# A change to a kernel

A Trainium2 kernel in raw Bass. Each change is traced through the code before it is run; then its result is given, and at the end why.

## The inputs

From the reference program:

~~~python
D_MODEL = 1024
BATCH = 1
SEQ = 256
DEPTH = 2
HEAD_DIM = 64
N_RET = 6
N_NSA = 6
N_KV = 2
HPG = N_NSA // N_KV
N_GM = 4
GM_DIM = 64
RET_W = N_RET * HEAD_DIM
NSA_W = N_NSA * HEAD_DIM
GM_W = N_GM * GM_DIM
MIX_W = RET_W + NSA_W + GM_W
RET_CHUNK = 128
CMP_LEN = 32
CMP_STRIDE = 16
SEL_BLOCK = 64
N_SEL = 16
WINDOW = 512
Q_BLOCK = 128
GM_CHUNK = 128
N_BUCKETS = 32
MAX_DISTANCE = 128
ROPE_THETA = 10000.0
D_FF = -(-8 * D_MODEL // (3 * 256)) * 256
SPLIT_SIZES = (RET_W, RET_W, RET_W, RET_W, NSA_W, 3 * 2 * N_KV * HEAD_DIM, 3 * N_NSA, 2 * GM_W)
IN_W = sum(SPLIT_SIZES)
EPS = 1e-6
BIG = 1e9
NEG = -1e30
N_EVEN = (DEPTH + 1) // 2
N_ODD = DEPTH // 2
HGRN_DIM = D_MODEL // 2
HGRN_HEAD_DIM = 128
HGRN_HEADS = HGRN_DIM // HGRN_HEAD_DIM
HGRN_CHUNK = 64
S5_DIM = D_MODEL - HGRN_DIM
S5_GROUP = 16
S5_GROUPS = S5_DIM // S5_GROUP
S5_STATE = 64
S5_DT_MIN = 1e-3
S5_DT_MAX = 1e-1
EVEN_IN = 4 * HGRN_DIM + S5_DIM
MLA_HEADS = 8
MLA_Q_RANK = 384
MLA_KV_RANK = 256
CONV_W = 3
def setup_inputs(seed=0):
    out = dict(first_inputs(seed))
    for name, value in second_inputs(seed + 1).items():
        if name != "x":
            out[name + "_2"] = value
    return out
def setup_inputs(seed=0):
    import zlib
    import numpy as np
    out = dict(_drawn_inputs(seed))
    spreads = {}
    factors = {'nsa_q_gain': 8.0,
     'nsa_k_gain': 8.0,
     'gm_b': 5.1,
     'norm_mix_g_2': 3.899,
     'norm_ffn_g_2': 3.883,
     'final_norm_g_2': 8.285,
     'hgrn_norm_g_2': 8.0,
     's5_a_re_2': 64.0,
     's5_a_im_2': 47.624,
     's5_log_dt_2': 50.2,
     's5_b_re_2': 64.0,
     's5_b_im_2': 64.0,
     's5_c_re_2': 64.0,
     's5_c_im_2': 64.0,
     's5_b_glu_2': 25.153,
     'mla_q_norm_g_2': 8.0,
     'mla_kv_norm_g_2': 8.0,
     'ffn_conv_b_2': 5.701}
    for name, (base, spread) in spreads.items():
        noise = np.random.default_rng([zlib.crc32(name.encode()), seed]).standard_normal(out[name].shape)
        drawn = base * np.exp(spread * noise) if base else spread * noise
        out[name] = __import__('jax').numpy.asarray(drawn.astype(out[name].dtype))
    for name, factor in factors.items():
        out[name] = (out[name] * factor).astype(out[name].dtype)
    return out
~~~

## The kernel

This version passes the check below. Parts that the changes do not touch are left out, as marked.

~~~python
from contextlib import ExitStack
import numpy as np
import concourse.bass as bass
from concourse import mybir
F32 = mybir.dt.float32
F32R = mybir.dt.float32r
I32 = mybir.dt.int32
ALU = mybir.AluOpType
ACT = mybir.ActivationFunctionType
AX_X = mybir.AxisListType.X
P = 128
T = 256
NT = T // P
D = 1024
KC = D // P
DEPTH = 2
HD = 64
NH = 6
HPG = 3
RET_W = NH * HD
IN_W = 3218
O_RQ, O_RK, O_RV, O_RG = 0, RET_W, 2 * RET_W, 3 * RET_W
O_NQ = 4 * RET_W
O_KV = O_NQ + RET_W
O_NG = O_KV + 768
O_GM = O_NG + 18
GM_W = 256
NCMP = 15
CMP_LEN, CMP_STRIDE = 32, 16
# ... lines 30 to 34 left out
COLS = 512
# ... lines 36 to 53 left out
def shape_constants():
    f = np.float32
    p = np.arange(P)
    ident = np.eye(P, dtype=f)
    triu = (p[:, None] <= p[None, :]).astype(f)
# ... lines 59 to 64 left out
    rope = np.stack([np.cos(ang), np.sin(ang)], 1).astype(f)
    rope = rope.reshape(NT, P, 2, half).transpose(1, 0, 2, 3)
# ... lines 67 to 69 left out
    decay = dec[:, :P, :].transpose(1, 0, 2).astype(f)
# ... lines 71 to 89 left out
        self.own, self.others = {}, {}
    def made(self, sem):
        self.own[sem.name] = self.own.get(sem.name, 0) + 1
        return self.own[sem.name]
    def next(self, sem, n=1):
        self.others[sem.name] = self.others.get(sem.name, 0) + n
        return self.others[sem.name]
# ... lines 97 to 99 left out
    def turn(self):
        return self.free[self.n % len(self.free)], self.n // len(self.free)
    def fill(self, name):
        self.at[name] = self.n
        self.n += 1
        return self.bank(name)
    def bank(self, name):
        return self.t[:, self.at[name] % len(self.full), :]
    def fills(self, name):
        return self.full[self.at[name] % len(self.full)], 1
    def filled(self, name):
        return self.full[self.at[name] % len(self.full)], self.at[name] // len(self.full) + 1
    def frees(self, name):
        return self.free[self.at[name] % len(self.free)], 1
    def freed(self, name):
        return self.free[self.at[name] % len(self.free)], self.at[name] // len(self.free) + 1
class Weights:
# ... lines 117 to 123 left out
    def load(self, name):
        slot = len(self.pieces) % len(self.landed)
        self.count[slot] += 16 * len(self.manifest[name][1])
        self.pieces.append([name, slot, self.count[slot], None])
        return self.landed[slot], self.count[slot]
    def plain(self):
        name, slot = self.pieces[-1][:2]
        return self.raw[:, slot, 0:self.size(name)]
    def release(self, sem, value):
        self.pieces[-1][3] = (sem, value)
# ... lines 134 to 152 left out
def build(nc, a, out):
    ctx = ExitStack()
    with ctx:
# ... lines 156 to 161 left out
        rows = sb("rows", [P, NT, D])
        hTh = sb("hTh", [P, KC, T], F32R)
        hTl = sb("hTl", [P, KC, T], F32R)
        NRAW, NPAIR, PIECE = 3, 3, 2048
        wraw = sb("wraw", [P, NRAW, PIECE])
        wpair = sb("wpair", [P, NPAIR, 2, PIECE], F32R)
        ident = sb("ident", [P, P])
        triu = sb("triu", [P, P])
        tri64 = sb("tri64", [P, HC])
        causal = sb("causal", [P, T])
        rope = sb("rope", [P, NT, 2, HD // 2])
# ... lines 173 to 182 left out
        ss = sb("ss", [P, 64])
        rs = sb("rs", [P, 64])
# ... lines 185 to 200 left out
        c1 = Carve()
        proj = c1("p (t n) -> p t n", NT * IN_W, t=NT)
        decay = c1("p (h n) -> p h n", NH * T, h=NH)
        bias = c1("p (h n) -> p h n", NH * 3 * P, h=NH)
        peT = c1("p (j k) -> p j k", 2 * DEPTH * CMP_LEN, rows=HD, j=2 * DEPTH)
        gains = c1("p (l k d) -> p l k d", DEPTH * 4 * HD, l=DEPTH, k=4)
        gmws = c1("p (l g n) -> p l g n", DEPTH * 4 * P, l=DEPTH, g=4)
        cw2 = c1("p (j n) -> p j n", DEPTH * 2 * HD, rows=HD, j=2 * DEPTH)
# ... lines 209 to 222 stand in the diff
        qn = c1("p (t n) -> p t n", NT * RET_W, t=NT)
        kn = c1("p (t n) -> p t n", NT * 256, t=NT)
        wsT = c1("p (g n) -> p g n", 4 * P, g=4)
        vn = c1("p (t n) -> p t n", NT * GM_W, t=NT)
        h1 = c1("p (j n) -> p j n", 2 * 30, rows=HD, j=2)
        kc = c1(None, 256, rows=16)
        kcn = c1(None, P, rows=16)
        s_c = c1("p (q n) -> p q n", NT * NH * NCMP, q=NT * NH)
        nmax = c1(None, 32)
        lsum = c1("p (t h b) -> p t h b", 36, t=NT, h=NH)
        gate = c1("p (t h b) -> p t h b", 36, t=NT, h=NH)
        osum = qn
        rsq = rows[:, :, RET_W:2 * RET_W]
        free_rows = rows[:].rearrange("p t n -> p (t n)")
        rtmp = [free_rows[:, 0:768], free_rows[:, 768:1536], qk[:, 0:768], qk[:, 768:1536]]
# ... lines 238 to 295 left out
        acc = Banks(accum, [sem(f"acc_full{i}") for i in range(4)], [sem(f"acc_free{i}") for i in range(4)])
        wk = Banks(work, [sem(f"work_full{i}") for i in range(4)], [sem(f"work_free{i}") for i in range(4)])
# ... lines 298 to 300 left out
        def panel(name, w, k, cols):
            c0, c1_ = cols
            n, kc = c1_ - c0, k // P
# ... lines 304 to 316 left out
        IN_COLS = [(c, min(c + COLS, IN_W)) for c in range(0, IN_W, COLS)]
# ... lines 318 to 358 left out
        S = {n: sem(n) for n in names}
        W = Weights(wraw, wpair, [sem(f"raw_in{i}") for i in range(NRAW)], S["w_low"], man)
# ... lines 361 to 364 left out
        def vec(at, n, src, slot=0):
# ... lines 366 to 398 left out
        def _(pe):
            ln, own = Counts(), S["pe_chain"]
            mm = nc.tensor.matmul
            tr = nc.tensor.transpose
# ... lines 403 to 498 left out
            for k, n in enumerate((NVEC, 88, 88)):
                pe.wait_ge(*wk.turn())
                b = wk.fill(("vec", k))
                tr(b[:, 0:n], vraw[0:n, k, :], ident[0:n, 0:n]).then_inc(*wk.fills(("vec", k)))
            pe.wait_ge(*wk.turn())
            b = wk.fill(("pe",))
            tr(b[0:HD, 0:P], peraw, ident[:]).then_inc(*wk.fills(("pe",)))
            pe.wait_ge(*wk.turn())
            b = wk.fill(("line",))
            mm(b[0:NH, :], relb[:], onehot, start=True, stop=True).then_inc(*wk.fills(("line",)))
            for l in range(DEPTH):
                hT_of(("mix", l))
                def in_panel(g):
                    rows_by(("in", l, g), IN_COLS[g][1] - IN_COLS[g][0])
                def ret_score(h):
                    pe.wait_ge(*wk.turn())
                    b = wk.fill(("rs", l, h))
# ... lines 516 to 523 stand in the diff
                        pe.wait_ge(*wk.turn())
                        b = wk.fill(("rT", l, t, k))
                        for q in range(3):
# ... lines 527 to 536 stand in the diff
                    o.append(acc.fill(("ro", l, t)))
                def ret_out(h):
                    pe.wait_ge(*wk.freed(("rs", l, h)))
                    s = sT[:, h % 4, :]
                    e = slice(h * HD, (h + 1) * HD)
                    v = [proj[:, t, O_RV + h * HD:O_RV + (h + 1) * HD] for t in range(NT)]
                    i = mm(o[0][:, e], s[:, 0:P], v[0], start=True, stop=True)
                    if h == NH - 1:
                        i.then_inc(*acc.fills(("ro", l, 0)))
                    mm(o[1][:, e], s[:, P:2 * P], v[0], start=True, stop=False)
                    i = mm(o[1][:, e], s[:, 2 * P:3 * P], v[1], start=False, stop=True)
                    if h == NH - 1:
# ... lines 549 to 608 stand in the diff
                for g in range(4):
# ... lines 610 to 630 stand in the diff
                    t, h = steps[n]
                    g, q = h // HPG, h % HPG
                    r = slice(HD * g, HD * g + HD)
# ... lines 634 to 636 left out
                    for br in range(2):
                        i = mm(b[:, br * T:br * T + K], qTn[r, q, t * P:(t + 1) * P], kTn[r, br, 0:K], start=True, stop=True)
# ... lines 639 to 649 left out
                def weigh(n):
# ... lines 651 to 663 left out
                    for br in range(2):
# ... lines 665 to 668 left out
                        if h == NH - 1:
                            i.then_inc(*acc.fills(("no", l, t, 1 + br)))
# ... lines 671 to 907 left out
        def _(act):
# ... lines 909 to 951 left out
            def ffn(n, tag):
                normed_high(n)
                v = vecs[:, tag - 1, :] if tag >= 2 else None
                for s in range(NSTEP):
# ... lines 956 to 959 left out
                    for f in chunks:
# ... lines 961 to 964 left out
                        if tag < 2:
                            fn(sg[:, f % 4, :], b[:, 0:T], ACT.Silu).then_inc(S["act_silu"], 1)
                        else:
                            fn(sg[:, f % 4, :], b[:, 0:T], ACT.Identity, scale=v[:, 44 + f:45 + f], bias=v[:, 66 + f:67 + f]).then_inc(S["conv_in"], 1)
                    if tag >= 2:
                        for f in chunks:
                            act.wait_ge(S["conv_done"], ln.next(S["conv_done"]))
                            fn(sg[:, f % 4, :], sg[:, f % 4, :], ACT.Silu).then_inc(S["act_silu"], 1)
                    split_high(1)
                    for f in chunks:
# ... lines 975 to 977 left out
                        fn(hidh[:, f % 4, :], sg[:, f % 4, :], ACT.Copy).then_inc(S["hid_high"], 1)
                    if s:
                        split_high(1)
            act.dma_start(ident[:], a["const_ident"]).then_inc(S["ident_in"], 16)
            for dst, src in P1:
                act.dma_start(dst, src, allow_slow_non_contiguous=True).then_inc(S["params_in"], 16)
            for dst, src in TABLES:
                act.dma_start(dst, src, allow_slow_non_contiguous=True).then_inc(S["tables_in"], 16)
# ... lines 986 to 989 left out
            fn(line, b[0:NH, :], ACT.Copy).then_inc(*wk.frees(("line",)))
# ... lines 991 to 995 left out
            for l in range(DEPTH):
                if l:
                    norm()
                normed_high(("mix", l))
                if l == 0:
# ... lines 1001 to 1050 stand in the diff
                    act.wait_ge(S["scores_ready"], ln.next(S["scores_ready"]))
                    for br in range(2):
                        s = probs[n % 4][:, br * T:br * T + K]
                        i = fn(s, s, ACT.Exp, bias=nmax[:, 2 * (n % 4) + br:2 * (n % 4) + br + 1], accum_out=lsum[:, t, h, 1 + br:2 + br])
                    i.then_inc(S["probs_ready"], 1)
                def probsT(n):
# ... lines 1057 to 1065 left out
                    fn(pT[:, n % 3, 0:w], b[:, 0:w], ACT.Copy).then_inc(*wk.frees(("pT", l, n)))
                for n in range(NT * NH + LAG):
                    if n < NT * NH:
                        exps(n)
                    if n == 0:
                        for k in range(3):
                            act.wait_ge(*wk.filled(("pcT", l, k)))
                            b = wk.bank(("pcT", l, k))
                            fn(pcT[0:NCMP, 4 * k:4 * k + 4, :], b[0:NCMP, :].rearrange("p (q n) -> p q n", q=4), ACT.Copy).then_inc(*wk.frees(("pcT", l, k)))
# ... lines 1075 to 1080 left out
                if l == DEPTH - 1:
                    act.wait_ge(S["mixed"], ln.next(S["mixed"], DEPTH))
                    for dst, src in P2:
                        act.dma_start(dst, src, allow_slow_non_contiguous=True).then_inc(S["s5_params_in"], 16)
# ... lines 1085 to 1213 left out
        def _(pool):
# ... lines 1215 to 1233 left out
            def heads(c0, n, width, parts=P):
                pool.wait_ge(S["head_sums"], ln.next(S["head_sums"]))
                inverse_root(parts, c0, n, width, S["head_scale"])
            def s5_tables():
# ... lines 1238 to 1299 left out
                for r, (f1, f2, op) in enumerate(((cr, ci, ALU.subtract), (ci, cr, ALU.add))):
# ... lines 1301 to 1304 left out
                    for g in range(2):
                        p_ = slice(64 * g, 64 * g + 64)
                        to = S["s5_pad"] if r and g else own
                        tt(bpad[r][p_, :, 16 * g:16 * g + 16], bx[0][p_], bx[1][p_], op).then_inc(to, 1)
                        pool.wait_ge(to, ln.made(to))
# ... lines 1310 to 1314 left out
                while n < T:
# ... lines 1316 to 1326 left out
                    to = S["table_done"] if 2 * n == T else own
                    tt(sinT[:, :, n:2 * n], A, B, ALU.add).then_inc(to, 1)
                    pool.wait_ge(to, ln.made(to))
# ... lines 1330 to 1338 left out
                    pool.wait_ge(own, ln.made(own))
                    n *= 2
            pool.wait_ge(S["ident_in"], 16)
# ... lines 1342 to 1350 stand in the diff
            heads(4, 8, 128)
            for q in range(4):
                co, si = cosT[:, 4 * q:4 * q + 4, :], sinT[:, 4 * q:4 * q + 4, :]
# ... lines 1354 to 1369 left out
        def _(dve):
# ... lines 1371 to 1373 left out
            def over(ap, n):
                return ap.unsqueeze(len(ap.shape)).to_broadcast(list(ap.shape) + [n])
            def across(ap, at, n):
                s = list(ap.shape)
                return ap.unsqueeze(at).to_broadcast(s[:at] + [n] + s[at:])
            lows = [0]
            def split_low(n):
                for k in range(lows[0], min(lows[0] + n, len(W.split))):
                    dve.wait_ge(S["w_high"], k + 1)
                    hi, lo = W.pair(k)
                    tt(lo, W.source(k), hi, ALU.subtract).then_inc(S["w_low"], 1)
                    lows[0] = k + 1
# ... lines 1386 to 1452 left out
            def rotate(src, cos, sin, heads, tmp):
                lo, hi = src[:, :, :, 0:32], src[:, :, :, 32:64]
                c, s = across(cos, 2, heads), across(sin, 2, heads)
                tmp = [tmp[k].rearrange("p (t h d) -> p t h d", t=NT, h=heads) for k in range(4)]
                for k, (p_, q_) in enumerate(((lo, c), (hi, s), (hi, c), (lo, s))):
                    tt(tmp[k], p_, q_, ALU.mult).then_inc(own, 1)
                    dve.wait_ge(own, ln.made(own))
                tt(lo, tmp[0], tmp[1], ALU.subtract).then_inc(own, 1)
                dve.wait_ge(own, ln.made(own))
                tt(hi, tmp[2], tmp[3], ALU.add).then_inc(own, 1)
                dve.wait_ge(own, ln.made(own))
            def combine(l, t):
# ... lines 1465 to 1470 left out
                for br in range(3):
                    dve.wait_ge(*acc.filled(("no", l, t, br)))
                    b = acc.bank(("no", l, t, br))[:, 0:RET_W].rearrange("p (h d) -> p h d", d=HD)
                    o = dst if br == 0 else osum[:, t, :].rearrange("p (h d) -> p h d", d=HD)
                    tt(o, b, over(gate[:, t, :, br], HD), ALU.mult).then_inc(*acc.frees(("no", l, t, br)))
                    dve.wait_ge(*acc.freed(("no", l, t, br)))
                    if br:
                        to = S["mixed"] if t and br == 2 else own
                        tt(dst, dst, o, ALU.add).then_inc(to, 1)
                        dve.wait_ge(to, ln.made(to))
            dve.wait_ge(S["x_in"], 16)
            dve.sem_inc(S["x_ready"], NT)
# ... lines 1483 to 1489 left out
            v.tensor_copy(peT[:].rearrange("p j k -> p (j k)"), b[0:HD, 0:P]).then_inc(*wk.frees(("pe",)))
# ... lines 1491 to 1506 left out
            dve.wait_ge(own, ln.made(own))
            tt(lbt[:, 8:12], lbt[:, 8:12], lbt[:, 12:16], ALU.add).then_inc(own, 1)
            dve.wait_ge(own, ln.made(own))
# ... lines 1510 to 1542 stand in the diff
                sq = nsq.rearrange("p (t n) -> p t n", t=NT)
                tt(sq, q3, q3, ALU.mult).then_inc(own, 1)
                dve.wait_ge(own, ln.made(own))
                ssv = ss[:, 4:24].rearrange("p (t n) -> p t n", t=NT)
                v.tensor_reduce(ss[:, 4:16].rearrange("p (t h) -> p t h", t=NT), sq.rearrange("p t (h d) -> p t h d", d=HD), AX_X, ALU.add).then_inc(own, 1)
                dve.wait_ge(own, ln.made(own))
                sk4 = sk.rearrange("p (t b n) -> p t b n", t=NT, b=2)
                for t in range(NT):
                    tt(sk4[:, t], k4[:, t], k4[:, t], ALU.mult).then_inc(own, 1)
# ... lines 1552 to 1563 stand in the diff
                    src = proj[:, t, O_NQ:O_KV].rearrange("p (g q d) -> p g q d", q=HPG, g=2)
                    tt(qv, src, over(rs[:, 4 + t * NH:4 + (t + 1) * NH].rearrange("p (g q) -> p g q", g=2), HD), ALU.mult).then_inc(own, 1)
                    dve.wait_ge(own, ln.made(own))
                    stt(qn[:, t, :].rearrange("p (h d) -> p h d", d=HD), qn[:, t, :].rearrange("p (h d) -> p h d", d=HD), HD ** -0.5,
                                across(gains[:, l, 0, :], 1, NH), ALU.mult, ALU.mult).then_inc(own, 1)
                    dve.wait_ge(own, ln.made(own))
                    kv_ = kn[:, t, :].rearrange("p (b g d) -> p b g d", b=2, g=2)
                    tt(kv_, k4[:, t].rearrange("p b (g d) -> p b g d", g=2),
                               over(rs[:, 16 + 4 * t:20 + 4 * t].rearrange("p (b g) -> p b g", b=2), HD), ALU.mult).then_inc(own, 1)
                    dve.wait_ge(own, ln.made(own))
# ... lines 1574 to 1595 stand in the diff
                dve.wait_ge(*wk.freed(("kc", l)))
                tt(kcn[0:NCMP, :], kc[0:NCMP, 0:P], kc[0:NCMP, 0:P], ALU.mult).then_inc(own, 1)
# ... lines 1598 to 1604 stand in the diff
                tt(kc3, kc3, across(gains[0:NCMP, l, 1, :], 1, 2), ALU.mult).then_inc(S["kc_rows"], 1)
                dve.wait_ge(S["kc_rows"], ln.made(S["kc_rows"]))
                dve.wait_ge(*wk.filled(("kcT", l)))
                b = wk.bank(("kcT", l))
                v.tensor_copy(kTc[:, 0:NCMP], b[:, 0:NCMP]).then_inc(*wk.frees(("kcT", l)))
                if l == 0:
                    dve.wait_ge(S["bias_in"], 16 * NH)
                for g in range(2):
                    dve.wait_ge(*wk.filled(("sc", l, g)))
                    b = wk.bank(("sc", l, g))[:, 0:NT * HPG * 16].rearrange("p (q n) -> p q n", n=16)
                    for t in range(NT):
                        at = (1 - t) * P + CMP_LEN - 1
                        i = tt(s_c[:, t * NH + g * HPG:t * NH + (g + 1) * HPG], b[:, t * HPG:(t + 1) * HPG, 0:NCMP],
                               bias[:, g * HPG:(g + 1) * HPG, at:at + 14 * CMP_STRIDE + 1:CMP_STRIDE], ALU.add)
# ... lines 1619 to 1621 left out
                        else:
                            i.then_inc(*wk.frees(("sc", l, g)))
                            dve.wait_ge(*wk.freed(("sc", l, g)))
                v.tensor_reduce(nmax[:, 8:20], s_c, AX_X, ALU.max).then_inc(own, 1)
# ... lines 1626 to 1637 stand in the diff
                    dve.wait_ge(*wk.filled(("s", l, n)))
                    b = wk.bank(("s", l, n)).rearrange("p (b n) -> p b n", b=2)[:, :, 0:K]
                    if n >= 4:
                        dve.wait_ge(*wk.filled(("pT", l, n - 4)))
                    s = probs[n % 4].rearrange("p (b n) -> p b n", b=2)[:, :, 0:K]
                    tt(s, b, across(bias[:, h, (1 - t) * P:(1 - t) * P + K], 1, 2), ALU.add).then_inc(*wk.frees(("s", l, n)))
                    dve.wait_ge(*wk.freed(("s", l, n)))
                    v.tensor_reduce(nmax[:, 2 * (n % 4):2 * (n % 4) + 2], s, AX_X, ALU.max, negate=True).then_inc(S["scores_ready"], 1)
                    if n == 1:
                        dve.wait_ge(*acc.filled(("gm", l)))
                        g_ = acc.bank(("gm", l)).rearrange("p (g t n) -> p g t n", g=4, t=NT)
                        for g in range(4):
                            dst = rows[:, :, 2 * RET_W + g * HD:2 * RET_W + (g + 1) * HD]
                            i = stt(dst, g_[:, g], vecs[:, 0, V_GMB + 4 * l + g:V_GMB + 4 * l + g + 1], proj[:, :, O_GM + g * HD:O_GM + (g + 1) * HD], ALU.add, ALU.mult)
                            if g < 3:
                                i.then_inc(own, 1)
                                dve.wait_ge(own, ln.made(own))
                            else:
# ... lines 1656 to 1661 stand in the diff
                            tt(r3, r3, over(rs[:, 36 + NH * t_:36 + NH * (t_ + 1)], HD), ALU.mult).then_inc(own, 1)
                            dve.wait_ge(own, ln.made(own))
                        tt(ro, ro, proj[:, :, O_RG:O_NQ], ALU.mult).then_inc(own, 1)
# ... lines 1665 to 1755 left out
            v.tensor_reduce(ss[:, 4:12], kk.rearrange("p t h n -> p (t h) n"), AX_X, ALU.add).then_inc(S["head_sums"], 1)
# ... lines 1757 to 1841 left out
            v.tensor_reduce(ss[:, 4:6], osq[:, :, 0:MQ], AX_X, ALU.add).then_inc(S["head_sums"], 1)
            dve.wait_ge(S["head_sums"], ln.made(S["head_sums"]))
            v.tensor_reduce(ss[:, 6:8], osq[:, :, MQ:MQ + MKV], AX_X, ALU.add).then_inc(S["head_sums"], 1)
# ... lines 1845 to 1852 left out
            for t in range(NT):
                ts(oin[:, t, 0:MQ], oin[:, t, 0:MQ], rs[:, 4 + t:5 + t], None, ALU.mult).then_inc(own, 1)
                dve.wait_ge(own, ln.made(own))
                to = S["odd_rows"] if t else own
# ... lines 1857 to 1945 left out
~~~

## The check

Each version is built for the chip and then run in the instruction-level simulator with its race detector on. The run must end, and the outputs must be finite and agree with the reference within bounds. A version can fail by a data race, a semaphore race, a deadlock, NaN or inf, wrong values, a read of memory that it has not written, or a refusal by the build. The simulator fills memory that was never written with NaN and refuses most reads of bytes that still belong to an earlier tile. The race detector takes semaphore waits and drains, with what follows from them, as order. Queue order serves between TensorE's matmuls and transposes, except in the row-tile case below; on another engine it does not order a compute instruction's write after an earlier compute instruction's read, whatever the distance. It also counts as data races, when nothing orders them, two engines on one PSUM bank and 32-partition quadrant, reads included; two matmuls from different row tiles of one tiling mode into one bank and quadrant; and two Pool instructions in which different Q7 cores both read or both write the same 16 partitions, the cores being counted from each operand's start partition. A wait on an engine's compute instruction covers its earlier compute instructions. Most reads of SBUF or PSUM bytes last written under another tensor's name are refused, padding included.

## Change 1, to the kernel above

~~~diff
--- before.py
+++ after.py
@@ -209,14 +209,15 @@
         qk = c1(None, 6 * T)
         qTr, kTr = (qk[:, k * 3 * T:(k + 1) * 3 * T].rearrange("p (b n) -> p b n", b=3) for k in range(2))
         probs = [qk[:, 0:512], qk[:, 512:1024], proj[:, 0, 0:512], proj[:, 1, 0:512]]
-        qTn = c1("p (b n) -> p b n", 3 * T, b=3)
-        kTn = c1("p (b n) -> p b n", 2 * T, b=2)
+        qkn = c1(None, 5 * T)
+        qTn = qkn[:, 0:3 * T].rearrange("p (b n) -> p b n", b=3)
+        kTn = qkn[:, 3 * T:].rearrange("p (b n) -> p b n", b=2)
+        aT = qkn[0:HD, 0:4 * T].rearrange("p (j g n) -> p j g n", j=2, g=2)
         kTc = c1(None, 16)
         blocks = c1(None, 2 * CMP_LEN * 30)
         blk = blocks[0:HD].rearrange("p (j l n) -> p j l n", j=2, l=CMP_LEN)
         pcT = blocks[0:16, 0:NT * NH * P].rearrange("p (q n) -> p q n", q=NT * NH)
         onehot, line = blocks[0:NBUCKET + 1, 0:LINE], blocks[0:NH, LINE:2 * LINE]
-        aT = proj[0:HD, :, 0:512].rearrange("p j (g n) -> p j g n", g=2)
         turned = c1(None, 1536)
         sT = turned.rearrange("p (b n) -> p b n", b=4)
         pT = turned.rearrange("p (b n) -> p b n", b=3)
@@ -516,8 +517,51 @@
                     r = slice(HD * (h % 2), HD * (h % 2) + HD)
                     mm(b[:, 0:T], kTr[r, h // 2, 0:P], qTr[r, h // 2, :], start=True, stop=True)
                     mm(b[:, T:T + P], kTr[r, h // 2, P:T], qTr[r, h // 2, P:T], start=True, stop=True).then_inc(*wk.fills(("rs", l, h)))
-                for g in range(3):
+                for g in (3, 4, 5):
                     in_panel(g)
+                pe.wait_ge(*acc.freed(("in", l, 4, NT - 1)))
+                for j in range(2):
+                    pe.wait_ge(*wk.turn())
+                    b = wk.fill(("aT", l, j))
+                    for g in range(2):
+                        for t in range(NT):
+                            c = O_KV + j * P + g * HD
+                            i = tr(b[0:HD, (g * NT + t) * P:(g * NT + t + 1) * P], proj[:, t, c:c + HD], ident[:])
+                    i.then_inc(*wk.fills(("aT", l, j)))
+                in_panel(0)
+                pe.wait_ge(S["blocks_ready"], ln.next(S["blocks_ready"]))
+                pe.wait_ge(*wk.turn())
+                b = wk.fill(("h1", l))
+                for j in range(2):
+                    pe.wait_ge(*W.load(("w1", l, j)))
+                    w1 = W.plain()[0:HD].rearrange("p (l h) -> p l h", l=CMP_LEN)
+                    for k in range(CMP_LEN):
+                        i = mm(b[0:HD, j * 32:j * 32 + 30], w1[:, k, :], blk[:, j, k, :], start=(k == 0), stop=(k == CMP_LEN - 1))
+                    W.release(*wk.filled(("h1", l)))
+                i.then_inc(*wk.fills(("h1", l)))
+                in_panel(1)
+                pe.wait_ge(S["nsa_rows"], ln.next(S["nsa_rows"]))
+                for t in range(NT):
+                    pe.wait_ge(*wk.turn())
+                    b = wk.fill(("nqT", l, t))
+                    for q in range(3):
+                        i = tr(b[:, q * P:(q + 1) * P], qn[:, t, q * P:(q + 1) * P], ident[:])
+                    i.then_inc(*wk.fills(("nqT", l, t)))
+                pe.wait_ge(*wk.turn())
+                b = wk.fill(("nkT", l))
+                for br in range(2):
+                    for t in range(NT):
+                        i = tr(b[:, (br * NT + t) * P:(br * NT + t + 1) * P], kn[:, t, br * P:(br + 1) * P], ident[:])
+                i.then_inc(*wk.fills(("nkT", l)))
+                pe.wait_ge(*wk.freed(("h1", l)))
+                pe.wait_ge(*wk.turn())
+                b = wk.fill(("kc", l))
+                for j in range(2):
+                    for g in range(2):
+                        c = (j * 2 + g) * HD
+                        i = mm(b[0:NCMP, c:c + HD], h1[:, j, g * NCMP:(g + 1) * NCMP], cw2[:, 2 * l + j, :], start=True, stop=True)
+                i.then_inc(*wk.fills(("kc", l)))
+                in_panel(2)
                 pe.wait_ge(S["rotated"], ln.next(S["rotated"]))
                 for t in range(NT):
                     for k, off in enumerate((O_RQ, O_RK)):
@@ -527,10 +571,22 @@
                             i = tr(b[:, q * P:(q + 1) * P], proj[:, t, off + q * P:off + (q + 1) * P], ident[:])
                         i.then_inc(*wk.fills(("rT", l, t, k)))
                 pe.wait_ge(*wk.freed(("rT", l, NT - 1, 1)))
-                in_panel(3)
-                for h in range(3):
-                    ret_score(h)
-                in_panel(4)
+                pe.wait_ge(S["kc_rows"], ln.next(S["kc_rows"]))
+                pe.wait_ge(*wk.turn())
+                b = wk.fill(("kcT", l))
+                tr(b[:, 0:NCMP], kcn[0:NCMP, :], ident[0:NCMP, 0:NCMP]).then_inc(*wk.fills(("kcT", l)))
+                pe.wait_ge(*wk.freed(("nkT", l)))
+                pe.wait_ge(*wk.freed(("kcT", l)))
+                for g in range(2):
+                    pe.wait_ge(*wk.turn())
+                    b = wk.fill(("sc", l, g))
+                    r = slice(HD * g, HD * g + HD)
+                    for t in range(NT):
+                        for q in range(HPG):
+                            c = (t * HPG + q) * 16
+                            i = mm(b[:, c:c + NCMP], qTn[r, q, t * P:(t + 1) * P], kTc[r, 0:NCMP], start=True, stop=True)
+                    i.then_inc(*wk.fills(("sc", l, g)))
+                in_panel(6)
                 o = []
                 for t in range(NT):
                     pe.wait_ge(*acc.turn())
@@ -549,60 +605,16 @@
                         i.then_inc(*acc.fills(("ro", l, 1)))
                     else:
                         i.then_inc(S["ret_mixed"], 1)
-                for h in range(2):
-                    ret_out(h)
-                    ret_score(3 + h)
-                pe.wait_ge(*acc.freed(("in", l, 4, NT - 1)))
-                for j in range(2):
-                    pe.wait_ge(*wk.turn())
-                    b = wk.fill(("aT", l, j))
-                    for g in range(2):
-                        for t in range(NT):
-                            c = O_KV + j * P + g * HD
-                            i = tr(b[0:HD, (g * NT + t) * P:(g * NT + t + 1) * P], proj[:, t, c:c + HD], ident[:])
-                    i.then_inc(*wk.fills(("aT", l, j)))
-                ret_out(2)
-                ret_score(5)
-                in_panel(5)
-                for h in range(3, NH):
-                    ret_out(h)
-                in_panel(6)
-                pe.wait_ge(S["blocks_ready"], ln.next(S["blocks_ready"]))
-                pe.wait_ge(*wk.turn())
-                b = wk.fill(("h1", l))
-                for j in range(2):
-                    pe.wait_ge(*W.load(("w1", l, j)))
-                    w1 = W.plain()[0:HD].rearrange("p (l h) -> p l h", l=CMP_LEN)
-                    for k in range(CMP_LEN):
-                        i = mm(b[0:HD, j * 32:j * 32 + 30], w1[:, k, :], blk[:, j, k, :], start=(k == 0), stop=(k == CMP_LEN - 1))
-                    W.release(*wk.filled(("h1", l)))
-                i.then_inc(*wk.fills(("h1", l)))
-                pe.wait_ge(S["nsa_rows"], ln.next(S["nsa_rows"]))
-                for t in range(NT):
-                    pe.wait_ge(*wk.turn())
-                    b = wk.fill(("nqT", l, t))
-                    for q in range(3):
-                        i = tr(b[:, q * P:(q + 1) * P], qn[:, t, q * P:(q + 1) * P], ident[:])
-                    i.then_inc(*wk.fills(("nqT", l, t)))
-                pe.wait_ge(*wk.turn())
-                b = wk.fill(("nkT", l))
-                for br in range(2):
-                    for t in range(NT):
-                        i = tr(b[:, (br * NT + t) * P:(br * NT + t + 1) * P], kn[:, t, br * P:(br + 1) * P], ident[:])
-                i.then_inc(*wk.fills(("nkT", l)))
+                for h in range(NH + 3):
+                    if h >= 3:
+                        ret_out(h - 3)
+                    if h < NH:
+                        ret_score(h)
                 pe.wait_ge(*wk.turn())
                 b = wk.fill(("wsT", l))
                 for g in range(4):
                     i = tr(b[:, g * P:(g + 1) * P], gmws[:, l, g, :], ident[:])
                 i.then_inc(*wk.fills(("wsT", l)))
-                pe.wait_ge(*wk.freed(("h1", l)))
-                pe.wait_ge(*wk.turn())
-                b = wk.fill(("kc", l))
-                for j in range(2):
-                    for g in range(2):
-                        c = (j * 2 + g) * HD
-                        i = mm(b[0:NCMP, c:c + HD], h1[:, j, g * NCMP:(g + 1) * NCMP], cw2[:, 2 * l + j, :], start=True, stop=True)
-                i.then_inc(*wk.fills(("kc", l)))
                 pe.wait_ge(S["gm_rows"], ln.next(S["gm_rows"]))
                 pe.wait_ge(*acc.turn())
                 b = acc.fill(("gm", l))
@@ -610,21 +622,6 @@
                     i = mm(b[:, g * P:(g + 1) * P].rearrange("p (t n) -> p t n", t=NT), wsT[:, g, :],
                            vn[:, :, g * HD:(g + 1) * HD], start=True, stop=True)
                 i.then_inc(*acc.fills(("gm", l)))
-                pe.wait_ge(S["kc_rows"], ln.next(S["kc_rows"]))
-                pe.wait_ge(*wk.turn())
-                b = wk.fill(("kcT", l))
-                tr(b[:, 0:NCMP], kcn[0:NCMP, :], ident[0:NCMP, 0:NCMP]).then_inc(*wk.fills(("kcT", l)))
-                pe.wait_ge(*wk.freed(("nkT", l)))
-                pe.wait_ge(*wk.freed(("kcT", l)))
-                for g in range(2):
-                    pe.wait_ge(*wk.turn())
-                    b = wk.fill(("sc", l, g))
-                    r = slice(HD * g, HD * g + HD)
-                    for t in range(NT):
-                        for q in range(HPG):
-                            c = (t * HPG + q) * 16
-                            i = mm(b[:, c:c + NCMP], qTn[r, q, t * P:(t + 1) * P], kTc[r, 0:NCMP], start=True, stop=True)
-                    i.then_inc(*wk.fills(("sc", l, g)))
                 steps = [(t, h) for t in range(NT) for h in range(NH)]
                 banks = {}
                 def score(n):
@@ -1001,50 +998,50 @@
                     act.wait_ge(S["line_out"], 16)
                     for h in range(NH):
                         act.dma_start(bias[:, h, :], bass.AP(bias_line, h * P * LINE + P - 1, [[LINE - 1, P], [1, 3 * P]])).then_inc(S["bias_in"], 16)
-                for g, (c0, c1_) in enumerate(IN_COLS):
-                    if g < 5:
+                for n, g in enumerate((3, 4, 5, 0, 1, 2, 6)):
+                    c0, c1_ = IN_COLS[g]
+                    if n < 5:
                         split_high(1)
                     for t in range(NT):
                         act.wait_ge(*acc.filled(("in", l, g, t)))
                         b = acc.bank(("in", l, g, t))
                         fn(proj[:, t, c0:c1_], b[:, 0:c1_ - c0], ACT.Copy).then_inc(*acc.frees(("in", l, g, t)))
-                    if g < 5:
+                    if n < 5:
                         split_high(1)
+                    if g == 5:
+                        for j in range(2):
+                            act.wait_ge(*wk.filled(("aT", l, j)))
+                            b = wk.bank(("aT", l, j))
+                            fn(aT[:, j].rearrange("p g n -> p (g n)"), b[0:HD, :], ACT.Copy).then_inc(*wk.frees(("aT", l, j)))
+                    if g == 0:
+                        act.wait_ge(*wk.filled(("h1", l)))
+                        b = wk.bank(("h1", l))
+                        fn(h1, b[0:HD, 0:64].rearrange("p (j n) -> p j n", j=2)[:, :, 0:30], ACT.Gelu_apprx_tanh).then_inc(*wk.frees(("h1", l)))
+                    if g == 1:
+                        for t in range(NT):
+                            act.wait_ge(*wk.filled(("nqT", l, t)))
+                            b = wk.bank(("nqT", l, t))
+                            fn(qTn[:, :, t * P:(t + 1) * P], b[:, 0:384].rearrange("p (b n) -> p b n", b=3), ACT.Copy).then_inc(*wk.frees(("nqT", l, t)))
+                        act.wait_ge(*wk.filled(("nkT", l)))
+                        b = wk.bank(("nkT", l))
+                        fn(kTn.rearrange("p b n -> p (b n)"), b, ACT.Copy).then_inc(*wk.frees(("nkT", l)))
                     if g == 2:
-                        act.wait_ge(*acc.freed(("in", l, 2, NT - 1)))
-                        fn(proj[:, :, O_RG:O_NQ], proj[:, :, O_RG:O_NQ], ACT.Silu).then_inc(S["silu_ready"], 1)
                         for t in range(NT):
                             for k, dst in enumerate((qTr, kTr)):
                                 act.wait_ge(*wk.filled(("rT", l, t, k)))
                                 b = wk.bank(("rT", l, t, k))
                                 fn(dst[:, :, t * P:(t + 1) * P], b[:, 0:384].rearrange("p (b n) -> p b n", b=3), ACT.Copy).then_inc(*wk.frees(("rT", l, t, k)))
-                    if g == 4:
-                        for j in range(2):
-                            act.wait_ge(*wk.filled(("aT", l, j)))
-                            b = wk.bank(("aT", l, j))
-                            fn(aT[:, j].rearrange("p g n -> p (g n)"), b[0:HD, :], ACT.Copy).then_inc(*wk.frees(("aT", l, j)))
-                    if g == 5:
-                        for t in range(NT):
-                            act.wait_ge(*acc.filled(("ro", l, t)))
-                            b = acc.bank(("ro", l, t))
-                            fn(rows[:, t, 0:RET_W], b[:, 0:RET_W], ACT.Copy).then_inc(*acc.frees(("ro", l, t)))
                 split_high(1)
                 act.wait_ge(*acc.freed(("in", l, 6, NT - 1)))
                 fn(proj[:, :, O_GM:IN_W], proj[:, :, O_GM:IN_W], ACT.Gelu_apprx_tanh).then_inc(S["gelu_ready"], 1)
-                act.wait_ge(*wk.filled(("h1", l)))
-                b = wk.bank(("h1", l))
-                fn(h1, b[0:HD, 0:64].rearrange("p (j n) -> p j n", j=2)[:, :, 0:30], ACT.Gelu_apprx_tanh).then_inc(*wk.frees(("h1", l)))
                 fn(gate.rearrange("p t h b -> p t (h b)"), proj[:, :, O_NG:O_GM], ACT.Tanh, scale=0.5).then_inc(S["gates_ready"], 1)
-                for t in range(NT):
-                    act.wait_ge(*wk.filled(("nqT", l, t)))
-                    b = wk.bank(("nqT", l, t))
-                    fn(qTn[:, :, t * P:(t + 1) * P], b[:, 0:384].rearrange("p (b n) -> p b n", b=3), ACT.Copy).then_inc(*wk.frees(("nqT", l, t)))
-                act.wait_ge(*wk.filled(("nkT", l)))
-                b = wk.bank(("nkT", l))
-                fn(kTn.rearrange("p b n -> p (b n)"), b, ACT.Copy).then_inc(*wk.frees(("nkT", l)))
+                fn(proj[:, :, O_RG:O_NQ], proj[:, :, O_RG:O_NQ], ACT.Silu).then_inc(S["silu_ready"], 1)
                 act.wait_ge(S["cmp_scores"], ln.next(S["cmp_scores"]))
                 fn(s_c, s_c, ACT.Exp).then_inc(S["cmp_exp"], 1)
-                act.wait_ge(S["cmp_exp"], ln.made(S["cmp_exp"]))
+                for t in range(NT):
+                    act.wait_ge(*acc.filled(("ro", l, t)))
+                    b = acc.bank(("ro", l, t))
+                    fn(rows[:, t, 0:RET_W], b[:, 0:RET_W], ACT.Copy).then_inc(*acc.frees(("ro", l, t)))
                 def exps(n):
                     t, h = n // NH, n % NH
                     K = P * (t + 1)
@@ -1342,9 +1339,9 @@
             for l in range(DEPTH):
                 norm()
                 heads(4, 20, HD)
+                heads(32, 2, HD, NCMP)
                 heads(24, 8, HD)
                 heads(36, 12, HD)
-                heads(32, 2, HD, NCMP)
                 norm()
             s5_tables()
             norm()
@@ -1510,33 +1507,9 @@
             split_low(NPAIR - 1)
             for l in range(DEPTH):
                 into_hT(("mix", l), V_ATTN + KC * l)
-                split_low(4)
-                def decay_scores(heads_):
-                    for h in heads_:
-                        dve.wait_ge(*wk.filled(("rs", l, h)))
-                        b = wk.bank(("rs", l, h))
-                        if h >= 4:
-                            dve.wait_ge(S["ret_mixed"], (NH - 1) * l + h - 3)
-                        tt(sT[:, h % 4, 0:T], b[:, 0:T], decay[:, h, :], ALU.mult)
-                        tt(sT[:, h % 4, T:T + P], b[:, T:T + P], decay[:, h, 0:P], ALU.mult).then_inc(*wk.frees(("rs", l, h)))
+                split_low(6)
                 if l == 0:
                     dve.wait_ge(S["tables_in"], 16 * len(TABLES))
-                dve.wait_ge(*acc.freed(("in", l, 1, NT - 1)))
-                rotate(proj[:, :, 0:2 * RET_W].rearrange("p t (h d) -> p t h d", d=HD), rope[:, :, 0, :], rope[:, :, 1, :], 2 * NH, rtmp)
-                dve.sem_inc(S["rotated"], 1)
-                split_low(4)
-                decay_scores(range(3))
-                split_low(2)
-                decay_scores(range(3, NH))
-                dve.wait_ge(*wk.freed(("aT", l, 1)))
-                for j in range(2):
-                    for g in range(2):
-                        src = aT[:, j, g, :]
-                        win = bass.AP(src.tensor, src.offset, [list(src.ap[0]), [1, CMP_LEN], [CMP_STRIDE, NCMP]])
-                        to = S["blocks_ready"] if j and g else own
-                        tt(blk[:, j, :, g * NCMP:(g + 1) * NCMP], win, over(peT[:, 2 * l + j, :], NCMP), ALU.add).then_inc(to, 1)
-                        dve.wait_ge(to, ln.made(to))
-                split_low(1)
                 dve.wait_ge(*acc.freed(("in", l, 5, NT - 1)))
                 q3 = proj[:, :, O_NQ:O_KV]
                 k4 = proj[:, :, O_KV + 256:O_KV + 768].rearrange("p t (b n) -> p t b n", b=2)[:, :, :, 0:P]
@@ -1552,12 +1525,15 @@
                     dve.wait_ge(own, ln.made(own))
                 v.tensor_reduce(ss[:, 16:24], sk.rearrange("p (q d) -> p q d", d=HD), AX_X, ALU.add).then_inc(S["head_sums"], 1)
                 dve.wait_ge(S["head_sums"], ln.made(S["head_sums"]))
-                dve.wait_ge(S["gelu_ready"], ln.next(S["gelu_ready"]))
-                zv = proj[:, :, O_GM + GM_W:IN_W]
-                tt(vn, zv, zv, ALU.mult).then_inc(own, 1)
-                dve.wait_ge(own, ln.made(own))
-                v.tensor_reduce(ss[:, 24:32].rearrange("p (t h) -> p t h", t=NT), vn.rearrange("p t (h d) -> p t h d", d=HD), AX_X, ALU.add).then_inc(S["head_sums"], 1)
-                dve.wait_ge(S["head_sums"], ln.made(S["head_sums"]))
+                dve.wait_ge(*wk.freed(("aT", l, 1)))
+                for j in range(2):
+                    for g in range(2):
+                        src = aT[:, j, g, :]
+                        win = bass.AP(src.tensor, src.offset, [list(src.ap[0]), [1, CMP_LEN], [CMP_STRIDE, NCMP]])
+                        to = S["blocks_ready"] if j and g else own
+                        tt(blk[:, j, :, g * NCMP:(g + 1) * NCMP], win, over(peT[:, 2 * l + j, :], NCMP), ALU.add).then_inc(to, 1)
+                        dve.wait_ge(to, ln.made(to))
+                split_low(1)
                 dve.wait_ge(S["head_scale"], ln.next(S["head_scale"]))
                 for t in range(NT):
                     qv = qn[:, t, :].rearrange("p (q g d) -> p g q d", q=HPG, g=2)
@@ -1574,22 +1550,7 @@
                     to = S["nsa_rows"] if t else own
                     tt(kv_, kv_, across(gains[:, l, 2:4, :], 2, 2), ALU.mult).then_inc(to, 1)
                     dve.wait_ge(to, ln.made(to))
-                dve.wait_ge(*acc.freed(("ro", l, NT - 1)))
-                ro = rows[:, :, 0:RET_W]
-                tt(rsq, ro, ro, ALU.mult).then_inc(own, 1)
-                dve.wait_ge(own, ln.made(own))
-                v.tensor_reduce(ss[:, 36:48].rearrange("p (t h) -> p t h", t=NT), rsq.rearrange("p t (h d) -> p t h d", d=HD), AX_X, ALU.add).then_inc(S["head_sums"], 1)
-                dve.wait_ge(S["head_sums"], ln.made(S["head_sums"]))
-                dve.wait_ge(S["head_scale"], ln.next(S["head_scale"]))
-                for t in range(NT):
-                    tt(vn[:, t, :].rearrange("p (h d) -> p h d", d=HD), zv[:, t, :].rearrange("p (h d) -> p h d", d=HD),
-                               over(rs[:, 24 + 4 * t:28 + 4 * t], HD), ALU.mult).then_inc(own, 1)
-                    dve.wait_ge(own, ln.made(own))
-                dve.wait_ge(*wk.filled(("wsT", l)))
-                b = wk.bank(("wsT", l)).rearrange("p (g n) -> p g n", g=4)
-                tt(wsT, b, across(triu[:], 1, 4), ALU.mult).then_inc(*wk.frees(("wsT", l)))
-                dve.wait_ge(*wk.freed(("wsT", l)))
-                dve.sem_inc(S["gm_rows"], 1)
+                split_low(2)
                 dve.wait_ge(*wk.filled(("kc", l)))
                 b = wk.bank(("kc", l))
                 v.tensor_copy(kc[0:NCMP, :], b[0:NCMP, 0:256]).then_inc(*wk.frees(("kc", l)))
@@ -1598,7 +1559,19 @@
                 dve.wait_ge(own, ln.made(own))
                 v.tensor_reduce(ss[0:NCMP, 32:34], kcn[0:NCMP, :].rearrange("p (g d) -> p g d", g=2), AX_X, ALU.add).then_inc(S["head_sums"], 1)
                 dve.wait_ge(S["head_sums"], ln.made(S["head_sums"]))
-                dve.wait_ge(S["head_scale"], ln.next(S["head_scale"], 2))
+                split_low(1)
+                def decay_scores(heads_):
+                    for h in heads_:
+                        dve.wait_ge(*wk.filled(("rs", l, h)))
+                        b = wk.bank(("rs", l, h))
+                        if h >= 4:
+                            dve.wait_ge(S["ret_mixed"], (NH - 1) * l + h - 3)
+                        tt(sT[:, h % 4, 0:T], b[:, 0:T], decay[:, h, :], ALU.mult)
+                        tt(sT[:, h % 4, T:T + P], b[:, T:T + P], decay[:, h, 0:P], ALU.mult).then_inc(*wk.frees(("rs", l, h)))
+                dve.wait_ge(*acc.freed(("in", l, 1, NT - 1)))
+                rotate(proj[:, :, 0:2 * RET_W].rearrange("p t (h d) -> p t h d", d=HD), rope[:, :, 0, :], rope[:, :, 1, :], 2 * NH, rtmp)
+                dve.sem_inc(S["rotated"], 1)
+                dve.wait_ge(S["head_scale"], ln.next(S["head_scale"]))
                 kc3 = kcn[0:NCMP, :].rearrange("p (g d) -> p g d", g=2)
                 tt(kc3, kc[0:NCMP, 0:P].rearrange("p (g d) -> p g d", g=2), over(rs[0:NCMP, 32:34], HD), ALU.mult).then_inc(own, 1)
                 dve.wait_ge(own, ln.made(own))
@@ -1626,12 +1599,36 @@
                 dve.wait_ge(own, ln.made(own))
                 tt(s_c, s_c, over(nmax[:, 8:20], NCMP), ALU.subtract).then_inc(S["cmp_scores"], 1)
                 dve.wait_ge(S["cmp_scores"], ln.made(S["cmp_scores"]))
+                decay_scores(range(3))
+                dve.wait_ge(S["gelu_ready"], ln.next(S["gelu_ready"]))
+                zv = proj[:, :, O_GM + GM_W:IN_W]
+                tt(vn, zv, zv, ALU.mult).then_inc(own, 1)
+                dve.wait_ge(own, ln.made(own))
+                v.tensor_reduce(ss[:, 24:32].rearrange("p (t h) -> p t h", t=NT), vn.rearrange("p t (h d) -> p t h d", d=HD), AX_X, ALU.add).then_inc(S["head_sums"], 1)
+                dve.wait_ge(S["head_sums"], ln.made(S["head_sums"]))
                 dve.wait_ge(S["cmp_exp"], ln.next(S["cmp_exp"]))
                 v.tensor_reduce(lsum[:, :, :, 0], s_c, AX_X, ALU.add).then_inc(own, 1)
                 dve.wait_ge(own, ln.made(own))
                 sc4 = s_c.rearrange("p (t h) n -> p t h n", t=NT)
                 tt(sc4, sc4, across(cmask[:], 2, NH), ALU.mult).then_inc(S["cmp_probs"], 1)
                 dve.wait_ge(S["cmp_probs"], ln.made(S["cmp_probs"]))
+                decay_scores(range(3, NH))
+                dve.wait_ge(S["head_scale"], ln.next(S["head_scale"]))
+                for t in range(NT):
+                    tt(vn[:, t, :].rearrange("p (h d) -> p h d", d=HD), zv[:, t, :].rearrange("p (h d) -> p h d", d=HD),
+                               over(rs[:, 24 + 4 * t:28 + 4 * t], HD), ALU.mult).then_inc(own, 1)
+                    dve.wait_ge(own, ln.made(own))
+                dve.wait_ge(*wk.filled(("wsT", l)))
+                b = wk.bank(("wsT", l)).rearrange("p (g n) -> p g n", g=4)
+                tt(wsT, b, across(triu[:], 1, 4), ALU.mult).then_inc(*wk.frees(("wsT", l)))
+                dve.wait_ge(*wk.freed(("wsT", l)))
+                dve.sem_inc(S["gm_rows"], 1)
+                dve.wait_ge(*acc.freed(("ro", l, NT - 1)))
+                ro = rows[:, :, 0:RET_W]
+                tt(rsq, ro, ro, ALU.mult).then_inc(own, 1)
+                dve.wait_ge(own, ln.made(own))
+                v.tensor_reduce(ss[:, 36:48].rearrange("p (t h) -> p t h", t=NT), rsq.rearrange("p t (h d) -> p t h d", d=HD), AX_X, ALU.add).then_inc(S["head_sums"], 1)
+                dve.wait_ge(S["head_sums"], ln.made(S["head_sums"]))
                 for n in range(NT * NH):
                     t, h = n // NH, n % NH
                     K = P * (t + 1)
@@ -1656,6 +1653,7 @@
                                 i.then_inc(*acc.frees(("gm", l)))
                                 dve.wait_ge(*acc.freed(("gm", l)))
                     if n == 2:
+                        dve.wait_ge(S["head_scale"], ln.next(S["head_scale"]))
                         dve.wait_ge(S["silu_ready"], ln.next(S["silu_ready"]))
                         for t_ in range(NT):
                             r3 = ro[:, t_, :].rearrange("p (h d) -> p h d", d=HD)
~~~

### Trace

**Step 1. Inventory, in diff order.**
- Carve: `qkn` (5T = 1280 columns) holds `qTn` and `kTn`. `aT` moves from `proj` to `qkn[0:HD, 0:4*T]`. There is no growth.
- PE: panel order becomes 3, 4, 5, 0, 1, 2, 6. `h1`, `nqT`, `nkT`, `kc`, `kcT` and `sc` move before panel 6; `rs`/`ro` work moves after it.
- ACT: the loop follows the new order with splits for `n < 5`; evacuations move, Silu moves later, and the wait on its own `cmp_exp` goes.
- Pool: `heads(32, 2, HD, NCMP)` becomes second.
- DVE: NSA squares, blocks, `nsa_rows`, `kc`, rotate, `kc_rows`, `sc`, three decays, Gelu sums, three decays, `vn`, `wsT`, `ro`. The `split_low` calls change from 4, 4, 2, 1 to 6, 1, 2, 1.

**Step 2. Does the shared `qkn` race?** ACT writes `aT` columns 0..1023 after `aT` is filled. DVE reads them after `wk.freed(("aT", l, 1))`, and increments `blocks_ready` and then `nsa_rows`. PE waits for `nsa_rows` before `nqT`, and ACT overwrites `qTn` only after `wk.filled(("nqT", l, t))`. The chain ACT, DVE, PE, ACT orders the overwrite. The view is legal: 4T = 4·256 gives j=2, g=2, n=256 on 64 partitions.

**Step 3. Pool order.** DVE produces sums in the order 4..23, 32..33 on 15 partitions, 24..31, 36..47. Pool now takes `heads(4,20)`, `heads(32,2)`, `heads(24,8)`, `heads(36,12)`. DVE waits for `head_scale` four times: before `qn`, before `kc3`, before `vn`, and at n == 2. Each wait meets its own increment.

**Step 4. Rotate scratch and retention.** Rotate waits for `acc.freed(("in", l, 1, NT - 1))`; panel 0 was evacuated earlier. It uses `rows` and `qk`, and ACT fills `qk` with `qTr`/`kTr` only after `rT`, which PE issues after `rotated`. The `sT` slots are h % 4: h=4 waits for `5l+1` and h=5 for `5l+2`. PE issues score 0, 1, 2, then out 0, score 3, out 1, score 4, out 2, score 5, then outs 3, 4, 5. Slot 0 is read by out 0 before DVE writes h=4. The aliases of `nsq` and `sk` are left out.

**Step 5. Weight pieces.** A 512-column panel has 8·512 = 4096 columns per partition, which suggests two pieces of 2048. Panel 6 has 3218 − 3072 = 146 columns, 1168 per partition, so one piece. That gives 13 split pieces k0..k12. The body of `panel` is left out, but this fits the counts. New assignment: in3 k0,1; in4 k2,3; in5 k4,5; in0 k6,7; in1 k8,9; in2 k10,11; in6 k12. The two `w1` pieces are plain, between k7 and k8.

**Step 6. Do the `w1` pieces block the ring?** With three raw slots, the pieces are k0..k7 = 0..7, w1 = 8, 9, k8 = 10, k9 = 11. Piece 11 shares slot 2 with piece 8, released by `wk.filled(("h1", l))`. ACT may stop at k9 before evacuating in0. PE can still fill in0, because its accumulator banks were freed after in4. DVE finishes blocks from `aT`, and PE then finishes `h1`. This wait resolves.

**Step 7. ACT split count.** ACT makes ten splits inside the loop, then one after panel 6 is evacuated. The post-loop split cannot supply k12, since ACT would be waiting for panel 6. The passing program therefore needs three splits made ahead. Then n=0 makes k3,k4; n=1 k5,k6; n=2 k7,k8; n=3 k9,k10; n=4 k11,k12; and the last makes k13, of the following panel. Old and new attention parts both hold 11 calls' worth.

**Step 8. DVE split count.** Old: 4+4+2+1 = 11, equal to ACT. New: 6+1+2+1 = 10. One is gone, and no printed line adds it elsewhere. `split_low(n)` advances `lows[0]` by exactly n, apart from the clamp at the end of `W.split`, so a later call does not make up the missing one.

Before the loop, `split_low(NPAIR - 1)` gives two. Whether `into_hT` gives a third is left out.

**Step 9. If `into_hT` gives none.** Layer 0: 2+6 gives k0..k7, +1 k8, +2 k9,k10, +1 k11. PE passes in2, `kcT` and `sc`, then `in_panel(6)` needs the low half of k12. DVE next stands in `decay_scores(range(3))` at `wk.filled(("rs", l, 0))`. PE issues `rs` only after panel 6. Each waits for the other. Formerly the 11th split came before any wait on PE work behind panel 6.

**Step 10. If `into_hT` gives one.** Layer 0: 3+10 gives k0..k12, so panel 6 runs. DVE leaves the part having made 13 where it used to make 14. The later calls are unchanged, so it stays one behind through the out panel and the feed-forward unless unseen code has slack. In layer 1 it enters with one fewer prepared: 2+10 = 12, so k12 of that layer is missing and the cycle of step 9 forms. The clamp cannot help, since weights of later stages follow.

**Step 11. The remaining waits.** ACT's wait for `cmp_scores` follows Silu, and DVE reaches it after `sc`, independent of `rs`. DVE's wait for `gelu_ready` follows three decays; ACT gives it after panel 6. ACT's `ro` evacuation comes after `cmp_exp`, while DVE needs `cmp_exp` before decays 3..5, so no cycle. Dropping ACT's own `cmp_exp` wait leaves `s_c` to DVE, which waits for that semaphore itself.

**Step 12. Weighing.** Buffer reuse, Pool order and the `w1` ring close on printed waits. The DVE split count does not: 10 against 11, and on both readings of the unseen `into_hT` PE comes to wait for a low half while DVE waits for PE. The doubt is unseen slack in later calls. The forecast is a deadlock, at panel 6 of layer 0 or from the accumulated lag later.

Verdict before the run: it deadlocks (chance of passing: 24 in 100).

### Result

The version deadlocked.

~~~text
DeadlockException: Deadlock detected!
simulate(): machine quiescent with 52 timeline(s) still parked — deadlock:
  core 0 I-10678: parked on SemWait { wait: SyncWait { sync_type: semaphore, id: 146, ant_name: Some("head_sums"), wait_mode: sem_ge_imm, wait_value: Some(7), wait_reg: None }, receive_overhead_ns: 35 }
  core 0 I-11722: parked on SemWait { wait: SyncWait { sync_type: semaphore, id: 109, ant_name: Some("work_full1"), wait_mode: sem_ge_imm, wait_value: Some(27), wait_reg: None }, receive_overhead_ns: 7 }
  core 0 I-13407: parked on SemWait { wait: SyncWait { sync_type: semaphore, id: 139, ant_name: Some("w_low"), wait_mode: sem_ge_imm, wait_value: Some(63), wait_reg: None }, receive_overhead_ns: 0 }
[cut]
~~~

## Trying a fix

Step 10 found it: `head_sums` 7 is Pool awaiting layer 1's Gelu sums, `w_low` 63 is PE at `in_panel(6)`, and `work_full1` 27 is likely DVE in `decay_scores(range(3))`. The message is cut. The eleventh split must follow `sc`, because k13's high half follows panel 6.

~~~diff
--- before.py
+++ after.py
@@ -1600,4 +1600,5 @@
                 tt(s_c, s_c, over(nmax[:, 8:20], NCMP), ALU.subtract).then_inc(S["cmp_scores"], 1)
                 dve.wait_ge(S["cmp_scores"], ln.made(S["cmp_scores"]))
+                split_low(1)
                 decay_scores(range(3))
                 dve.wait_ge(S["gelu_ready"], ln.next(S["gelu_ready"]))
~~~

DVE again makes eleven low halves per attention part, so layer 1 should begin with three ready and reach k12 before panel 6. The added call waits for k13's high half, which ACT makes after evacuating panel 6 and before waiting for `cmp_scores`. By then `rotated` and `kc_rows` are given and `sc` is evacuated, so no cycle forms. Layer 0 already ran in this order; left-out scratch aliases and a hidden race remain the risk. Chance of passing: 86 in 100.

The patched version passed the check.

The run confirms that the eleventh low split cures the fault, with the reordering kept; the patched version was not run on a chip. "must follow `sc`" is too strict: before `in_panel(6)` PE waits for `wk.freed(("kcT", l))`, not for the DVE's `sc` adds, so the code also allows a place just after the `kcT` copy. The call makes `decay_scores(range(3))` wait for k13's high half. That number, and "three ready", rest on left-out lines.

## Why change 1 failed

The rule comes from the code: `split_low(n)` advances `lows[0]` by n at most, so the DVE's calls must reach every piece whose low half PE waits for, and the DVE must not first wait for PE work behind that piece. Before the change 4, 4, 2 and 1 made eleven, and that protected panel 6. The semaphore waits can never be met, so a chip would hang too (not run); the Trainium skill names unsatisfiable waits as a cause of hangs.

The trace in hindsight. The forecast was right, and steps 8 and 10 decided it: ten low splits against eleven, with the lag striking at panel 6 of layer 1. Step 9 was a conditional branch, and the failing run closes it: Pool's wait belongs to layer 1, so layer 0's panel 6 already had its low half. Step 12 left both places open. The widths suggest 13 input, 4 output and 33 feed-forward pieces per layer, and 63 = 50 + 13 picks layer 1. The doubt about unseen slack in later calls is settled too, since there was not enough. Step 5's piece counts rested on the left-out body of `panel`, and steps 9 and 10 on the left-out body of `into_hT`; the message's 63 agrees with the counts.

To carry over. When work is reordered around hand-placed `split_low` and `split_high` calls, total the calls of each engine per layer before and after, and check that no call, and no piece that PE needs, stands behind a wait for work that needs it. A missing one may pass the first layer and block PE in the next.
